# A change to a kernel

A Trainium2 kernel in raw Bass. Each change is traced through the code before it is run; then its result is given, and at the end why.

## The inputs

From the reference program:

~~~python
D_MODEL = 1024
BATCH = 1
SEQ = 128
DEPTH = 2
DEC_BATCH = 1
DEC_SEQ = 512
PAST_LEN = 128
GRID_W = 64
N_MIXERS = 2
N_MLA_LAYERS = (DEPTH + 1) // 2
N_NAT_LAYERS = DEPTH // 2
MLA_HEADS = 16
MLA_NOPE_DIM = 64
MLA_ROPE_DIM = 32
MLA_V_DIM = 64
MLA_Q_LORA = 384
MLA_KV_LORA = 256
MLA_IN_DIM = MLA_Q_LORA + MLA_KV_LORA + MLA_ROPE_DIM
MLA_SCALE = (MLA_NOPE_DIM + MLA_ROPE_DIM) ** -0.5
ROPE_THETA = 10000.0
NAT_HEADS = 16
NAT_HEAD_DIM = D_MODEL // NAT_HEADS
NAT_SCALE = NAT_HEAD_DIM ** -0.5
WIN_H = 8
WIN_W = 16
Q_COLS = WIN_W
K_COLS = 2 * WIN_W
N_COL_BLOCKS = GRID_W // Q_COLS
N_EXPERTS = 16
N_GROUPS = 4
EXPERTS_PER_GROUP = N_EXPERTS // N_GROUPS
TOPK_GROUPS = 1
TOP_K = 2
D_EXPERT = 256
Q_BLOCK = 128
NORM_EPS = 1e-6
NEG_INF = -1e30
kernel_name = 'hybrid_mla_natten_grouped_moe_diffusion_step'
~~~

The reference program's inputs, by name, type and shape:

~~~text
x_prompt: float32 [1, 128, 1024]
x_sample: float32 [1, 512, 1024]
cache_mla_ckv: float32 [1, 1, 128, 256]
cache_mla_krope: float32 [1, 1, 128, 32]
cache_nat_k: float32 [1, 1, 128, 16, 64]
cache_nat_v: float32 [1, 1, 128, 16, 64]
c: float32 [1, 1024]
c_ctx: float32 [1024]
w_ada: float32 [2, 1024, 6144]
b_ada: float32 [2, 6144]
norm_mix: float32 [2, 1024]
norm_ffn: float32 [2, 1024]
norm_final: float32 [1024]
mla_w_in: float32 [1, 1024, 672]
mla_q_norm: float32 [1, 384]
mla_w_uq: float32 [1, 384, 1536]
mla_kv_norm: float32 [1, 256]
mla_w_ukv: float32 [1, 256, 2048]
mla_w_o: float32 [1, 1024, 1024]
nat_w_qkv: float32 [1, 1024, 3072]
nat_rpb: float32 [1, 16, 15, 31]
nat_w_o: float32 [1, 1024, 1024]
w_router: float32 [1024, 16]
router_bias: float32 [16]
moe_w_gate: float32 [2, 16, 1024, 256]
moe_w_up: float32 [2, 16, 1024, 256]
moe_w_down: float32 [2, 16, 256, 1024]
~~~

## The kernel

This version passes the check below. Parts that the changes do not touch are left out, as marked.

~~~python
from contextlib import ExitStack
import numpy as np
import concourse.bass as bass
from concourse import mybir
F32 = mybir.dt.float32
I32 = mybir.dt.int32
U32 = mybir.dt.uint32
ALU = mybir.AluOpType
ACT = mybir.ActivationFunctionType
AXX = mybir.AxisListType.X
P = 128
D = 1024
KD = D // P
NT = 5
CTX = 4
TOK = NT * P
DEPTH = 2
# ... lines 18 to 35 left out
MAXT = E + XTILES
TILES = MAXT + 2
STAT = E - 1
# ... lines 39 to 65 left out
        at = C_MASK + n * LOCAL
# ... lines 67 to 89 left out
def build(nc, a, o):
    with ExitStack() as ctx:
# ... lines 92 to 96 left out
        X = sb("resid", NT * D)
        W = sb("weights", 3 * 4096)
        HT = sb("ht", KD * TOK)
        R = sb("rows", 6 * D)
# ... lines 101 to 105 left out
        adab = sb("ada_bias", 2 * P)
        latG = sb("latG", QL + KVL)
        st = sb("stats", 160)
        rt = sb("route", 1340 + 96)
        rti = sb("slot_of", 6 * NT, P, U32)
        rtx = sb("tiles", 32, 1, I32)
        wrt = sb("wrouter", KD * E)
        info = sb("info", 30)
        PS = ctx.enter_context(nc.psum_tensor("PS", [P, 8 * 512], F32))
        mod = modT[:, :].rearrange("p (x c k) -> p x c k", x=2, c=2)
        ident = const[:, C_ID:C_ID + P]
        ones = const[:, C_ONE:C_ONE + 1].to_broadcast([P, P])
        tri = const[:, C_TRI:C_TRI + P]
        def x_(t):
            return X[:, t * D:(t + 1) * D]
# ... lines 121 to 127 stand in the diff
            assert off + n <= 20480
            v = BIG[:, off:off + n]
            return v if k is None else v.rearrange("p (k n) -> p k n", k=k)
        def bank(b, n=512, at=0):
            return PS[:, b * 512 + at:b * 512 + at + n]
        hT = HT[:, :].rearrange("p (k t) -> p k t", k=KD)
        OT = hT
        HB = [big(7296 + i * D, D) for i in range(NT)]
        HM = [big(5120 + i * D, D) for i in range(NT)]
        tmpw = [big(13824 + i * 512, 512) for i in range(2)]
        lat = big(7680, NT * IN_DIM, NT)
        q = big(0, 7680, NT)
        kTh = [big(7680 + i * 768, 768) for i in range(4)]
        qTh = [big(10752 + i * 640, 640) for i in range(4)]
        mv = big(13824, 6144, 6)
        krw = big(19968, 192, 6)
        cqT = R[:, 0:1920].rearrange("p (k t) -> p k t", k=3)
        ckvT = R[:, 1920:3456].rearrange("p (k t) -> p k t", k=2)
        Pm = [[R[:, 3456 + (2 * i + j) * 640:3456 + (2 * i + j + 1) * 640] for j in range(2)] for i in range(2)]
        PTm = [R[:, 0:1280], rt[:, 0:1280]]
        ckc = R[:, 5376:5632]
# ... lines 149 to 157 left out
        biasb = [R[:, i * 1152:(i + 1) * 1152].rearrange("p (v k) -> p v k", v=3) for i in range(4)]
        Pn = [[W[:, 4096 + (2 * i + j) * 384:4096 + (2 * i + j + 1) * 384] for j in range(2)] for i in range(3)]
        PTn = [[W[:, 6400 + (2 * i + j) * 384:6400 + (2 * i + j + 1) * 384] for j in range(2)] for i in range(2)]
# ... lines 161 to 164 left out
        actT = big(13312, DE, 2)
        yb = [big(13568 + i * D, D) for i in range(2)]
        grow = big(512, D)
        last_tok = big(1536, 15)
        moved_tok = big(1552, 13)
        last = big(1568, 26).rearrange("p (x n) -> p x n", x=2)
        moved = big(1600, 22).rearrange("p (x n) -> p x n", x=2)
        first_tok = big(1632, 1)
        tok_at, gate_at = info[:, 0:STAT], info[:, STAT:2 * STAT]
# ... lines 174 to 188 left out
        GU = [big(2304, 4096), big(15616, 4096), W[:, 0:4096], W[:, 4096:8192], HT[:, 0:4096]]
        DN = [W[:, 8192:10240], W[:, 10240:12288], R[:, 0:2048], R[:, 2048:4096]]
        gfin = HT[:, 4096:4096 + D]
# ... lines 192 to 199 left out
        NORMS = ("m0", "f0", "m1", "f1", "fin")
        n_sd, n_rs, n_ha, n_hd, n_tr, n_ta, n_td = (sem(f"norm_{n}") for n in (
            "sqrt", "rstd", "scaled", "h_dve", "transposed", "hT_act", "hT_dve"))
        n_st = sem("norm_stored")
        STORED = ("f0", "f1", "fin")
        def stored(norm):
            return 16 * NT * (2, 4, 5)[STORED.index(norm)]
        def upto(norm, tiles):
            return NORMS.index(norm) * NT + tiles
        def hcol(norm, tiles):
            return upto(norm, tiles) + (3 if norm != "m0" else 0)
        def plain(norm, tiles):
            return ("m0", "m1", "fin").index(norm) * NT + tiles
        def hrow(norm, tiles):
            return STORED.index(norm) * NT + tiles
# ... lines 215 to 217 left out
        m_mm, m_b, m_cp, m_st, m_tr, m_md = (sem(f"ada_{n}") for n in ("products", "bias_in", "rows", "stored", "transposed", "columns"))
# ... lines 219 to 243 left out
        rr_lt, rr_lc, rr_lg, rr_sg, rr_m, rr_cnt, rr_tot, rr_tab, rr_hot, rr_info = (sem(n) for n in (
            "logitsT_parts", "logitsT_copied", "logits", "scores", "choice", "ranks", "choices_summed", "tile_table", "first_slots", "first_info"))
        u_in = [sem(f"expert_gateup_in{i}") for i in range(5)]
        d_in = [sem(f"expert_down_in{i}") for i in range(4)]
        DNS = (4, 4, 3, 3)
        e_gw, e_dw, e_gi, e_ys = ([[sem(f"moe{l}_{n}{i}") for i in range(2)] for l in range(DEPTH)] for n in (
            "gateup_in", "down_in", "rows_in", "y_stored"))
        e_tab, e_next = ([sem(f"moe{l}_{n}") for l in range(DEPTH)] for n in ("tables_ready", "last_tiles_moved"))
        c_in = [sem(f"x_back{t}") for t in range(NT)]
        (e_tr, e_ta, e_td, e_gu, e_sg, e_ga, e_ac, e_at, e_ae, e_dn, e_gr, e_yd) = (
            [sem(f"moe{l}_{n}") for l in range(DEPTH)] for n in (
                "rowsT", "rowsT_act", "rowsT_dve", "gateup", "sigmoid", "silu", "acts", "actsT", "actsT_sbuf",
                "down", "gate_rows", "y_rows"))
        s_out = sem("outputs")
        e_gate = sem("gather_may_start")
# ... lines 259 to 268 stand in the diff
            return i if i < 4 else i - 8
        def row_rank(i):
            return i - 4 if i < 12 else i - 8
        def ada_bank(i):
            return 2 if 12 <= i < 16 else 3 if 4 <= i < 12 else 6 + i % 2
        def ada_out_at(i):
            return ada_bank(i) * 512 + (128 if 4 <= i < 12 else 0)
        def mod_at(i):
            return 2 * 512 + P if i >= 12 else 4 * 512 + i % 2 * P
        def source(what, l, j):
            return a["ada"][l, j] if what == "ada" else a["ukv"] if what == "ukv" else a[what][j]
        def w_rank(g, n):
            every = SLOTS_[0] + SLOTS_[1]
            at = n + g * len(SLOTS_[0])
            return every[:at].count(every[at])
        def w_slot(what, l=0, j=0):
            g = 0 if (what, l, j) in LOADS[0] else 1
            n = LOADS[g].index((what, l, j))
            return SLOTS_[g][n], w_rank(g, n)
        def w_wait(eng, what, l=0, j=0):
            slot, r = w_slot(what, l, j)
            eng.wait_ge(w_in[slot], 16 * (r + 1))
            return slot
        block = ctx.enter_context(nc.Block())
        @block.sync
        def _(sp):
            sp.dma_start(vecs[0:16, :], a["cond"]).then_inc(s_vec, 16)
            sp.dma_start(const[:, :], a["const"][:, 0:NCONST]).then_inc(s_const, 16)
            def static_load(g, n):
                if w_rank(g, n):
                    sp.wait_ge(w_used[SLOTS_[g][n]], w_rank(g, n))
                src = source(*LOADS[g][n])
                slot = SLOTS_[g][n]
                if slot == 3:
                    half = src.shape[1] // 2
                    sp.dma_start(R[:, 0:half], src[:, 0:half]).then_inc(w_in[slot], 16)
                    sp.dma_start(R[:, half:2 * half], src[:, half:]).then_inc(w_half, 16)
                else:
                    sp.dma_start(w_place(slot, src.shape[1]), src).then_inc(w_in[slot], 16)
            for n in range(len(LOADS[0])):
                if n == 1:
                    sp.wait_ge(b_in[2], 16)
                static_load(0, n)
                if LOADS[0][n] == ("ada", 1, 0):
# ... lines 313 to 324 left out
            for l in range(DEPTH):
# ... lines 326 to 328 left out
                def load_dn(n):
                    b = n % 4
                    sp.dma_start(DN[b], a["down"][l][n]).then_inc(d_in[b], 16)
                def static_done(slot):
                    return sum(x.count(slot) for x in SLOTS_[:l + 1])
# ... lines 334 to 345 left out
                load_dn(0)
                if l == 0:
                    load_dn(1)
                sp.wait_ge(e_gi[l][1], 16)
                if l == 1:
                    load_dn(1)
                sp.wait_ge(w_used[0], static_done(0))
                load_gu(2)
                sp.wait_ge(e_gi[l][0], 16)
                sp.wait_ge(n_hd, 2 * hrow(f"f{l}", NT))
                load_dn(2)
                if l == 0:
                    sp.wait_ge(w_used[1], static_done(1))
                    load_gu(3)
                load_dn(3)
                sp.wait_ge(rr_lg, NT * (l + 1))
                load_gu(4)
# ... lines 363 to 371 stand in the diff
                    free = sp.value_load(rtx[0:1, bass.ds(i + MAXT, 1)], min_val=11, max_val=21)
                    for j in range(2):
                        dn = sp.value_load(rtx[0:1, bass.ds(i * 2 + (STAT - 1 + j), 1)], min_val=0, max_val=E - 1)
                        gu = sp.value_load(rtx[0:1, bass.ds(i * 2 + (STAT + j), 1)], min_val=0, max_val=E - 1)
                        sp.wait_ge(e_dn[l], free + j)
# ... lines 377 to 392 stand in the diff
                            sp.wait_ge(c_in[NT - 1], 16)
                            for h in range(4):
                                bias_in_head(h)
            sp.wait_ge(s_out, 16 * 3)
            sp.wait_ge(ko_out, 16)
        @block.gpsimd
        def _(pool):
            chain = [0]
            def link(ins):
                chain[0] += 1
                ins.then_inc(s_pool, 1)
                pool.wait_ge(s_pool, chain[0])
            def spread(dst, l, cond, m, sm):
                pool.dma_start(dst, bass.AP(modD.tensor, ((l * 2 + cond) * 48 + m) * P, [[0, P], [1, D]])).then_inc(sm, 16)
            def rows_in(s, l, m):
# ... lines 408 to 432 left out
            for v, (d0, d1) in enumerate(((0, 31), (7, 23))):
                for r in range(ROWS):
                    ins = pool.tensor_scalar(toep[:, v, r, TOEP - 16 - d1:TOEP - 16 - d0, :], rpbr[:, 31 - d1:31 - d0, 7 - r:15 - r], -1.0, None, ALU.mult)
# ... lines 436 to 451 left out
            def rotate(src, dst, t, nh):
# ... lines 453 to 456 left out
                link(pool.tensor_tensor(tm[0], x1, cs, ALU.mult))
                link(pool.tensor_tensor(tm[1], x2, sn, ALU.mult))
                link(pool.tensor_tensor(tm[2], x1, sn, ALU.mult))
                link(pool.tensor_tensor(tm[3], x2, cs, ALU.mult))
# ... lines 461 to 470 left out
            pool.nop().then_inc(l_qr, 1)
# ... lines 472 to 476 left out
            pool.nop().then_inc(l_qr, 1)
# ... lines 478 to 508 left out
            for l in range(DEPTH):
# ... lines 510 to 519 left out
                def rows_of(token, par):
                    pool.indirect_dma_start(gat[par], None, hD[l], bass.IndirectOffsetOnAxis(
                        ap=token.bitcast(U32), axis=0)).then_inc(e_gi[l][par], 16)
                pool.wait_ge(n_st, stored(s))
                pool.wait_ge(n_tr, upto(s, NT))
                pool.wait_ge(rr_info, 2 * l + 1)
                rows_of(first_tok, 1)
                pool.wait_ge(rr_info, 2 * l + 2)
                rows_of(tok_at[:, 2:3], 0)
                def add_rows(token, par):
                    pool.indirect_dma_start(xD[l], bass.IndirectOffsetOnAxis(ap=token.bitcast(U32), axis=0),
                                            yb[par], None, compute_op=ALU.add).then_inc(e_ys[l][par], 16)
                def last_token(n):
                    return last_tok[:, n:n + 1]
                def add_static(n):
                    pool.wait_ge(e_yd[l], n + 1)
                    if n:
                        pool.wait_ge(e_ys[l][(n - 1) % 2], 16 * ((n - 1) // 2 + 1))
                    add_rows(tok_at[:, n:n + 1], n % 2)
                for n in range(3, STAT + 2):
                    if n == STAT:
                        pool.wait_ge(e_tab[l], 1)
                    pool.wait_ge(e_tr[l], n - 1)
                    rows_of(tok_at[:, n:n + 1] if n < STAT else last_token(n - STAT + 3), n % 2)
                    if n >= 4:
                        add_static(n - 4)
                add_static(STAT - 2)
                if l == 1:
                    pool.wait_ge(rr_lg, NT * 2)
                    pool.dma_start(gfin, bass.AP(a["gfin"].tensor, 0, [[0, P], [1, D]])).then_inc(r_ab, 16)
                pool.wait_ge(rr_tab, l + 1)
                trips = pool.value_load(rtx[0:1, 31:32], min_val=1, max_val=5)
                with pool.Fori(0, trips) as i:
                    for par in range(2):
                        pool.wait_ge(e_gi[l][par], i * 16 + 16 * 8)
                        pool.wait_ge(e_ys[l][par], i * 16 + 16 * 7)
                    pool.nop().then_inc(e_gate, 1)
                    pool.tensor_copy(moved_tok, last_tok[:, 2:15]).then_inc(e_next[l], 1)
                    pool.wait_ge(e_next[l], i * 2 + 1)
                    pool.nop().then_inc(e_gate, 1)
                    pool.tensor_copy(last_tok[:, 0:13], moved_tok).then_inc(e_next[l], 1)
# ... lines 561 to 573 stand in the diff
                add_rows(last_token(2), 0)
        @block.tensor
        def _(pe):
            def release(what, l=0, j=0):
                if w_used[w_slot(what, l, j)[0]] is not None:
                    pe.nop().then_inc(w_used[w_slot(what, l, j)[0]], 1)
            def transpose(dst, src, n=P):
                return pe.transpose(dst, src, const[0:n, C_ID:C_ID + n])
            def ada(l, j):
                i = l * 12 + (FRONT.index(j) if l * 12 + j < 4 else j)
                if i >= 2:
                    pe.wait_ge(m_cp, i if 4 <= i <= 16 else i - 1)
                if 13 <= i < 16:
                    pe.wait_ge(m_md, col_rank(i))
                slot = w_wait(pe, "ada", l, j)
                w = w_(slot, KD, 512)
                for k in range(KD):
                    if slot == 3 and k == KD // 2:
                        pe.wait_ge(w_half, 16)
                    for g in range(4):
                        ins = pe.matmul(PS[32 * g:32 * g + 2, ada_out_at(i):ada_out_at(i) + P], condT[:, 2 * k:2 * k + 2],
                                        w[:, k, g * P:(g + 1) * P], start=(k == 0), stop=(k == KD - 1))
                ins.then_inc(m_mm, 1)
                pe.wait_ge(m_mm, i + 1)
                release("ada", l, j)
# ... lines 599 to 660 left out
            def first_rows(l, tiles, halves=(0, 1)):
                for t in tiles:
# ... lines 663 to 705 left out
            ada(0, FRONT[0])
# ... lines 707 to 712 left out
            ada(0, FRONT[1])
            x_transposes("m0", 4)
            mod_transpose(1)
            for p in (2, 3):
                ada(0, FRONT[p])
                mod_transpose(p)
            w = [w_(w_wait(pe, "win", 0, j), KD, 336) for j in range(1)]
            for u, (t, j) in enumerate(WIN):
# ... lines 721 to 725 left out
                if u in (4, 5, 7, 9):
                    lat_transposes((4, 5, 7, 9).index(u))
# ... lines 728 to 836 left out
            for w in range(NW + 2):
                if w < NW:
# ... lines 839 to 847 left out
                    if i == (1 if p else 0):
                        if w:
                            pe.wait_ge(a_ex, 2 * w)
                        ada(0, 4 + p)
# ... lines 852 to 871 left out
            def out_projection(l):
# ... lines 873 to 876 left out
                for t in range(NT):
# ... lines 878 to 903 left out
                    if l == 0 and t < 4:
                        ada(1, t)
# ... lines 906 to 916 left out
                first_rows(l, (NT - 1,)).then_inc(e_tr[l], 1)
                first_tokens(l)
                totals(l)
            def moe(l):
                trips = None
                def rows_T(par, gi):
                    pe.wait_ge(e_gi[l][par], gi)
                    for c in range(KD):
                        ins = transpose(bank(3, P, c * P), gat[par][:, c * P:(c + 1) * P])
                    ins.then_inc(e_tr[l], 1)
                def gateup(b, w_in_, w_ready, rows_ready):
                    pe.wait_ge(w_in_, w_ready)
                    pe.wait_ge(e_ta[l], rows_ready)
                    pe.wait_ge(e_td[l], rows_ready)
                    w = GU[b].rearrange("p (k n) -> p k n", k=KD)
                    for k in range(KD):
                        ins = pe.matmul(bank(0), gatT[:, k, :], w[:, k, :], start=(k == 0), stop=(k == KD - 1))
                    ins.then_inc(e_gu[l], 1)
                def acts_T(ready):
                    pe.wait_ge(e_ac[l], ready)
# ... lines 937 to 943 stand in the diff
                        pe.wait_ge(e_yd[l], free)
# ... lines 945 to 951 stand in the diff
                    if n == 0:
                        tile_tables(l)
                    if n < STAT - 1:
                        rows_T((n + 1) % 2, 16 * (n // 2 + 1))
                    if n:
                        b = (n - 1) % 4
                        down(b, d_in[b], 16 * (DNS[b] * l + (n - 1) // 4 + 1), n, n - 1 or None)
                    acts_T(n + 1)
                pe.wait_ge(rr_tab, l + 1)
                trips = pe.value_load(rtx[0:1, 31:32], min_val=1, max_val=5)
                with pe.Fori(0, trips) as i:
                    rows_T(1, i * 16 + 16 * 8)
                    for j in range(2):
                        gateup(j, e_gw[l][j], i * 16 + 16, i * 2 + (STAT + 1 + j))
                        if j == 0:
# ... lines 967 to 973 stand in the diff
            out_projection(0)
            moe(0)
            def v_unit(u):
# ... lines 977 to 983 stand in the diff
            for u, (t, j) in enumerate(WIN):
                if u == 2:
                    wv.append(w_(w_wait(pe, "qkv", 0, 5), KD, 512))
                pe.wait_ge(n_ta, hcol("m1", t + 1))
                pe.wait_ge(n_td, hcol("m1", t + 1))
# ... lines 989 to 996 stand in the diff
            pe.wait_ge(kc_in, 32)
            for c in range(KD):
                ins = transpose(bank(0, P, c * P), kcr[:, c * P:(c + 1) * P])
            ins.then_inc(kc_tr, 1)
            for n, u in enumerate(QK):
                if n % 4 == 0:
                    w = w_(w_wait(pe, "qkv", 0, u // 4), KD, 512)
                if n == 1:
                    pe.wait_ge(kc_ta, 1)
                    pe.wait_ge(kc_td, 1)
                if n >= 2:
                    pe.wait_ge(qk_ea if n % 2 == 0 else qk_ed, n // 2)
                b = (2, 0)[n % 2]
                m = u % 4
# ... lines 1011 to 1014 left out
                if n % 4 == 3:
                    pe.wait_ge(qk_mm, n + 1)
                    release("qkv", 0, u // 4)
                if n in ADA_QK:
                    ada(1, 8 + ADA_QK.index(n))
# ... lines 1020 to 1089 left out
        def _(act):
# ... lines 1091 to 1095 left out
            def rms(s, t):
                i = NORMS.index(s)
# ... lines 1098 to 1102 left out
            def f_stage(l):
                s = f"f{l}"
                def store(t):
                    act.wait_ge(n_hd, 2 * hrow(s, t + 1))
                    act.dma_start(hD[l][t * P:(t + 1) * P, :], HB[t]).then_inc(n_st, 16)
# ... lines 1108 to 1119 left out
                for t in range(NT):
# ... lines 1121 to 1130 left out
                    act.dma_start(xD[l][t * P:(t + 1) * P, :], x_(t)).then_inc(n_st, 16)
# ... lines 1132 to 1141 left out
            def norm_fin():
                for t in range(NT + 2):
# ... lines 1144 to 1146 left out
                    if t >= 2:
                        v = t - 2
                        act.wait_ge(n_ha, plain("fin", v + 1))
                        act.dma_start(o["y"][v * P:(v + 1) * P, :], HB[v]).then_inc(n_st, 16)
                act.wait_ge(n_st, stored("fin"))
# ... lines 1152 to 1174 left out
            junk = R[:, 5632:5632 + QL]
# ... lines 1176 to 1273 left out
            def moe(l):
                def rows_T(ready, b=3):
                    act.wait_ge(e_tr[l], ready)
                    act.activation(gatT[:, 0:4, :], bank(b).rearrange("p (c n) -> p c n", c=4), ACT.Copy).then_inc(e_ta[l], 1)
                def sigmoid(ready, free):
                    act.wait_ge(e_gu[l], ready)
                    if free is not None:
                        act.wait_ge(e_ga[l], free)
                    act.activation(sig, bank(0, DE), ACT.Sigmoid).then_inc(e_sg[l], 1)
                act.wait_ge(n_st, stored(f"f{l}"))
                rows_T(1, 4)
                for n in range(STAT):
                    sigmoid(n + 1, n or None)
                    if n < STAT - 1:
                        rows_T(n + 2)
                act.wait_ge(rr_tab, l + 1)
                trips = act.value_load(rtx[0:1, 31:32], min_val=1, max_val=5)
                with act.Fori(0, trips) as i:
                    rows_T(i * 2 + (STAT + 1))
                    for j in range(2):
                        sigmoid(i * 2 + (STAT + 1 + j), i * 2 + (STAT + j))
                        if j == 0:
                            rows_T(i * 2 + (STAT + 2))
                warm(ACT.Sqrt)
                act.wait_ge(e_ys[l][0], trips * 16 + 16 * 8)
                act.wait_ge(e_ys[l][1], trips * 16 + 16 * 7)
                for t in range(NT):
                    act.dma_start(x_(t), xD[l][t * P:(t + 1) * P, :]).then_inc(c_in[t], 16)
            f_stage(0)
            moe(0)
            def v_out(u):
                act.wait_ge(g_mm, AT_MM["vproj"] + u + 1)
                t, j = WIN[u]
                act.activation(nv[:, t, j * 512:(j + 1) * 512], bank(4), ACT.Copy).then_inc(g_ea, 1)
            for t in range(NT + 1):
                if t < NT:
                    act.wait_ge(c_in[t], 16)
                    rms("m1", t)
                if t >= 1:
                    v = t - 1
                    act.wait_ge(n_tr, upto("m1", v + 1))
                    for k in range(4):
                        ins = act.activation(hT[:, k, v * P:(v + 1) * P], bank(2 * (v % 2), P, k * P), ACT.Identity,
                                             scale=mod[:, 1, v // CTX, k:k + 1], bias=mod[:, 0, v // CTX, k:k + 1])
                    ins.then_inc(n_ta, 1)
                if t == 3:
                    v_out(0)
            for u in (2, 4, 6, 8):
                v_out(u)
# ... lines 1323 to 1352 left out
        def _(dve):
# ... lines 1354 to 1358 left out
            def tt(dst, x, y, op):
                return dve.tensor_tensor(dst, x, y, op)
            def rstd(s, t):
                i = NORMS.index(s)
# ... lines 1363 to 1365 left out
            def norm_fin():
                i = NORMS.index("fin")
                rs = st[:, 50 + 5 * i:55 + 5 * i]
                for t in range(NT):
# ... lines 1370 to 1373 left out
                    dve.scalar_tensor_tensor(out=HB[t], in0=x_(t), scalar=rs[:, t:t + 1], in1=gfin, op0=ALU.mult, op1=ALU.mult).then_inc(n_ha, 1)
            def mod_copy(i):
                dve.wait_ge(m_mm, i + 1)
# ... lines 1377 to 1381 left out
            def mod_columns(i):
# ... lines 1383 to 1389 left out
                ins = tt(dst, src, vecT[:, at + 4 * j:at + 4 * j + 4].unsqueeze(1).to_broadcast([P, 2, 4]), ALU.add)
                if j >= 2:
                    link(ins)
                    gain = vecT[:, at + 16 + k0:at + 20 + k0].unsqueeze(1).to_broadcast([P, 2, 4])
                    ins = dve.scalar_tensor_tensor(out=dst, in0=dst, scalar=1.0, in1=gain, op0=ALU.add, op1=ALU.mult)
                ins.then_inc(m_md, 1)
            def ada_rows(i):
                dve.wait_ge(m_mm, i + 1)
# ... lines 1398 to 1402 left out
                ins = tt(modrow[:, :], PS[:, ada_out_at(i):ada_out_at(i) + P], adab[:, 0:P], ALU.add)
                if i % 12 in (8, 9):
                    link(ins)
                    ins = dve.scalar_tensor_tensor(out=modrow[:, :], in0=modrow[:, :], scalar=1.0, in1=adab[:, P:2 * P], op0=ALU.add, op1=ALU.mult)
# ... lines 1407 to 1413 left out
            tt(condT[:, :].rearrange("p (k c) -> p c k", c=2), vecT[:, 0:16].rearrange("p (c k) -> p c k", c=2),
               st[:, 144:160].rearrange("p (c k) -> p c k", c=2), ALU.mult).then_inc(s_cond, 1)
            def x_scaled(t):
                rstd("m0", t)
                dve.wait_ge(n_rs, t + 1)
                dve.tensor_scalar(HB[t], x_(t), st[:, 50 + t:51 + t], None, ALU.mult).then_inc(n_ha, 1)
# ... lines 1420 to 1422 left out
            def modulated(ks):
                for c0, c1 in ((0, 256), (256, 512), (512, 640)):
                    for k in ks:
                        c = c0 // 512
                        h = hT[:, k, c0:c1]
                        ins = dve.tensor_scalar(h, h, mod[:, 1, c, k:k + 1], mod[:, 0, c, k:k + 1], ALU.mult, ALU.add)
# ... lines 1429 to 1463 left out
            def lat_norm(t):
# ... lines 1465 to 1471 left out
                for (c0, c1), i in (((0, QL), at), ((QL, QL + KVL), at + 1)):
                    dve.scalar_tensor_tensor(out=lat[:, t, c0:c1], in0=lat[:, t, c0:c1], scalar=st[:, i:i + 1],
                                             in1=latG[:, c0:c1], op0=ALU.mult, op1=ALU.mult).then_inc(l_n, 1)
# ... lines 1475 to 1477 left out
            def q_store(u):
                dve.wait_ge(g_mm, AT_MM["uq"] + u + 1)
                n, t = divmod(u, NT)
                dve.tensor_scalar(q[:, t, n * 384:(n + 1) * 384], bank(5, 384), MLA_SCALE, None, ALU.mult).then_inc(g_ed, 1)
# ... lines 1482 to 1527 left out
            def o_out(l, w):
# ... lines 1529 to 1532 left out
                tt(ot, ot, PS[:, RB:RB + P], ALU.mult).then_inc(a_o, 1)
# ... lines 1534 to 1557 left out
            def tables_out(l):
                dve.wait_ge(rr_cnt, 8 * l + 8)
                spare = const[:, C_SPARE:C_SPARE + 1]
                toks, gates = bank(6, TILES), bank(6, TILES, TILES)
                dve.tensor_scalar(tok_at.bitcast(U32), toks[:, 0:STAT], spare, 2048.0, ALU.min, ALU.add).then_inc(rr_info, 1)
                link(dve.tensor_copy(gate_at, gates[:, 0:STAT]))
                for at in (last_tok[:, 2:15], last[:, 0]):
                    dve.tensor_scalar(at.bitcast(U32), toks[:, STAT - 1:], spare, 2048.0, ALU.min, ALU.add)
                dve.tensor_copy(last[:, 1], gates[:, STAT - 1:]).then_inc(e_tab[l], 1)
            def f_stage(l):
                s = f"f{l}"
                i = NORMS.index(s)
# ... lines 1570 to 1581 left out
                ext, base = (rt[:, 1000 + 16 * n:1016 + 16 * n] for n in range(2))
# ... lines 1583 to 1589 left out
                def x_half(t, j):
                    u = 2 * t + j
                    dve.wait_ge(g_mm, AT_MM[f"wo{l}"] + u + 1)
                    tt(tmpw[j], bank(4 + j), row(4 + t // CTX)[:, j * 512:(j + 1) * 512], ALU.mult).then_inc(g_ed, 1)
                    dve.wait_ge(g_ed, AT_ED[f"wo{l}"] + u + 1)
                    xs = x_(t)[:, j * 512:(j + 1) * 512]
                    ins = tt(xs, xs, tmpw[j], ALU.add)
                    if j == 1:
                        ins.then_inc(x_rdy, 1)
                def h_rows(t):
# ... lines 1600 to 1603 left out
                    for j in range(2):
                        n = slice(j * 512, (j + 1) * 512)
                        link(dve.scalar_tensor_tensor(out=HB[t][:, n], in0=x_(t)[:, n], scalar=rs[:, t:t + 1], in1=row(t // CTX)[:, n],
                                                      op0=ALU.mult, op1=ALU.mult))
                        tt(HB[t][:, n], HB[t][:, n], row(2 + t // CTX)[:, n], ALU.add).then_inc(n_hd, 1)
# ... lines 1609 to 1611 left out
                def groups(t):
# ... lines 1613 to 1615 left out
                    link(tt(bi[:, t, :], sc[:, t, :], rt[:, 1320:1336], ALU.add))
                    b = bi[:, t, :].rearrange("p (g q j) -> p g q j", q=2, j=2)
                    h4, l4 = (v.rearrange("p (g q) -> p g q", q=2) for v in (hi, lo))
                    tt(h4, b[:, :, :, 0], b[:, :, :, 1], ALU.max)
                    link(tt(l4, b[:, :, :, 0], b[:, :, :, 1], ALU.min))
                    tt(g_a, h4[:, :, 0], h4[:, :, 1], ALU.max)
                    tt(g_b, h4[:, :, 0], h4[:, :, 1], ALU.min)
                    link(tt(g_c, l4[:, :, 0], l4[:, :, 1], ALU.max))
                    link(tt(g_b, g_b, g_c, ALU.max))
                    link(tt(g_a, g_a, g_b, ALU.add))
                def first_max(dst, v, n, minus):
                    link(reduce(mx, v, ALU.max))
                    link(dve.scalar_tensor_tensor(out=key[:, 0:n], in0=v, scalar=mx, in1=first[:, 0:n], op0=ALU.is_equal, op1=ALU.mult))
# ... lines 1629 to 1633 left out
                def choose(t):
                    first_max(gm, g_a, G4, True)
                    m = ms[:, t, :]
                    link(dve.scalar_tensor_tensor(out=m.rearrange("p (g j) -> p g j", j=4), in0=gm.unsqueeze(2).to_broadcast([P, G4, 4]), scalar=-NEG,
                                                  in1=bi[:, t, :].rearrange("p (g j) -> p g j", j=4), op0=ALU.mult, op1=ALU.add))
                    for c in range(2):
                        first_max(oh[c][:, t, :], m, E, False)
                        if c == 0:
                            link(dve.scalar_tensor_tensor(out=m, in0=oh[0][:, t, :], scalar=3 * NEG, in1=m, op0=ALU.mult, op1=ALU.add))
                    ins = tt(M[:, t, :], oh[0][:, t, :], oh[1][:, t, :], ALU.add)
                    if t in (0, NT - 1):
                        ins.then_inc(rr_m, 1)
                    else:
                        link(ins)
                        tt(upto_M[t], upto_M[t - 1], M[:, t, :], ALU.add).then_inc(rr_m, 1)
                def first_places(t):
                    dve.wait_ge(rr_cnt, 8 * l + max(t + 1, 2))
                    link(dve.scalar_tensor_tensor(out=u2[:, t], in0=rank[:, t, 0:2], scalar=1.0, in1=M[:, t, 0:2], op0=ALU.add, op1=ALU.mult))
# ... lines 1652 to 1683 left out
                tt(upto_M[NT - 1], upto_M[NT - 2], M[:, NT - 1, :], ALU.add).then_inc(rr_tot, 1)
                link(tt(tm, oh[0], sc, ALU.mult))
                link(reduce(sm[4], tm, ALU.add))
                link(tt(tm, oh[1], sc, ALU.mult))
                link(reduce(sm[5], tm, ALU.add))
                dve.wait_ge(n_st, stored(s))
                dve.wait_ge(e_tr[l], 1)
                dve.tensor_copy(gatT[:, 4:8, :], bank(5).rearrange("p (c n) -> p c n", c=4)).then_inc(e_td[l], 1)
                info_out(l)
                link(tt(sm[6], sm[4], sm[5], ALU.add))
                link(dve.reciprocal(sm[7], sm[6]))
                for c in range(2):
                    tt(sm[10 + c], sm[4 + c], sm[7], ALU.mult)
                dve.wait_ge(rr_cnt, 8 * l + 7)
                w3 = wide[:, 0:E * 4].rearrange("p (e j) -> p e j", j=4)
                link(tt(w3, total.unsqueeze(2).to_broadcast([P, E, 4]), rk[:, K_STEP:K_STEP + 4].unsqueeze(1).to_broadcast([P, E, 4]), ALU.is_gt))
                link(reduce(ext, w3, ALU.add))
                w4 = wide.rearrange("p (e f) -> p e f", f=E)
                link(tt(w4, rk[:, K_LT:K_LT + E * E].rearrange("p (e f) -> p e f", f=E), ext.unsqueeze(1).to_broadcast([P, E, E]), ALU.mult))
                link(reduce(base, w4, ALU.add))
                incl = rt[:, 1032:1048]
                tt(incl, base, ext, ALU.add)
                link(dve.scalar_tensor_tensor(out=base, in0=base, scalar=float(P), in1=rk[:, K_BASE:K_BASE + E], op0=ALU.mult, op1=ALU.add))
                link(dve.scalar_tensor_tensor(out=pos, in0=rank, scalar=float(P), in1=base.unsqueeze(1).to_broadcast([P, NT, E]),
                                              op0=ALU.is_ge, op1=ALU.mult))
                link(tt(pos, pos, rank, ALU.add))
                link(tt(pos, pos, const[:, C_E128:C_E128 + E].unsqueeze(1).to_broadcast([P, NT, E]), ALU.add))
                for c in range(2):
                    link(tt(tm, oh[c], pos, ALU.mult))
# ... lines 1713 to 1718 left out
                link(tt(in_tile, rk[:, K_IOTA:K_IOTA + TILES].unsqueeze(1).to_broadcast([P, n, TILES]),
                        at[:, 0:n].unsqueeze(2).to_broadcast([P, n, TILES]), ALU.is_equal))
                for c in range(2):
                    q = slice(c * NT, (c + 1) * NT)
                    tt(paid[:, q, 0], in_tile[:, q], pay2.unsqueeze(2).to_broadcast([P, NT, TILES]), ALU.mult)
                tt(paid[:, :, 1], in_tile, rt[:, 970:980].unsqueeze(2).to_broadcast([P, n, TILES]), ALU.mult)
                tt(place, rk[:, K_IOTA:K_IOTA + P].unsqueeze(1).to_broadcast([P, n, P]),
# ... lines 1726 to 1730 left out
                link(tt(cm, incl[0:1, :].unsqueeze(1).to_broadcast([1, XTILES, E]),
# ... lines 1732 to 1738 left out
            def moe(l):
                def rows_T(ready):
                    dve.wait_ge(e_tr[l], ready)
                    dve.tensor_copy(gatT[:, 4:8, :], bank(4).rearrange("p (c n) -> p c n", c=4)).then_inc(e_td[l], 1)
                def acts(gate, ready, free):
                    dve.wait_ge(e_sg[l], ready)
                    tt(sig, sig, bank(0, DE), ALU.mult).then_inc(e_ga[l], 1)
                    dve.wait_ge(e_ga[l], ready)
                    if free is not None:
                        dve.wait_ge(e_at[l], free)
                    dve.scalar_tensor_tensor(out=actv, in0=sig, scalar=gate, in1=bank(0, DE, DE),
                                             op0=ALU.mult, op1=ALU.mult).then_inc(e_ac[l], 1)
                def acts_T(ready):
                    dve.wait_ge(e_at[l], ready)
                    dve.tensor_copy(actT, bank(5, DE).rearrange("p (c n) -> p c n", c=2)).then_inc(e_ae[l], 1)
                def gate_rows(token, first, second):
                    tok = token.bitcast(U32)
                    dve.tensor_scalar(rs_[:, 120:121], tok, float(CTX * P), None, ALU.is_lt)
                    dve.tensor_scalar(rs_[:, 121:122], tok, float(CTX * P), None, ALU.is_ge).then_inc(e_gr[l], 1)
                    dve.wait_ge(e_gr[l], first)
# ... lines 1759 to 1771 stand in the diff
                    if n == 2:
                        dve.wait_ge(e_tab[l], 1)
                    acts(gate_at[:, n:n + 1], n + 1, n or None)
                    if n < STAT - 1:
                        rows_T(n + 2)
# ... lines 1777 to 1800 stand in the diff
                dve.wait_ge(g_mm, AT_MM["vproj"] + u + 1)
                t, j = WIN[u]
                dve.tensor_copy(nv[:, t, j * 512:(j + 1) * 512], bank(5)).then_inc(g_ed, 1)
            for t in range(NT + 1):
                if t < NT:
                    rstd("m1", t)
# ... lines 1807 to 1812 stand in the diff
                    for k in range(4, 8):
                        ins = dve.tensor_scalar(hT[:, k, v * P:(v + 1) * P], bank(2 * (v % 2) + 1, P, (k - 4) * P),
# ... lines 1815 to 1822 stand in the diff
            for n in range(16):
                if n % 2:
                    u = QK[n]
                    dve.wait_ge(qk_mm, n + 1)
                    if u < 8:
                        dve.tensor_scalar(qT[:, u, :], bank(0, 640), -NAT_SCALE, None, ALU.mult).then_inc(qk_ed, 1)
                    else:
                        dve.tensor_copy(kT[:, u - 8, :], bank(0, 640)).then_inc(qk_ed, 1)
                if n in ADA_QK:
                    ada_rows(20 + ADA_QK.index(n))
                if n == 8:
                    dve.wait_ge(kc_tr, 2)
                    dve.tensor_copy(kout[:, 512:], bank(5)).then_inc(kc_td, 1)
            for w in range(NW + 3):
                if w < NW:
# ... lines 1838 to 1868 left out
def kernel(**inputs):
# ... lines 1870 to 1879 left out
    down = a["moe_w_down"].reshape(DEPTH, E, 2, P, D).transpose(0, 1, 3, 2, 4)
# ... lines 1881 to 1884 left out
    arrays = {
# ... lines 1886 to 1889 left out
        "ada": np.stack([chunks(w, 512) for w in a["w_ada"]], 0),
# ... lines 1891 to 1894 left out
        "qkv": chunks(a["nat_w_qkv"][0], 512),
        "wo1": chunks(a["nat_w_o"][0], 512),
        "gu": gu.reshape(DEPTH, E, P, KD * 2 * DE),
        "down": down.reshape(DEPTH, E, P, 2 * D),
# ... lines 1899 to 1911 left out
    ins = {n[3:]: nc.dram_tensor(n, v.shape, F32, kind="ExternalInput").ap() for n, v in arrays.items()}
# ... lines 1913 to 1920 left out
~~~

## The check

Each version is built for the chip and then run in the instruction-level simulator with its race detector on. The run must end, and the outputs must be finite and agree with the reference within bounds. A version can fail by a data race, a semaphore race, a deadlock, NaN or inf, wrong values, a read of memory that it has not written, or a refusal by the build. The simulator fills memory that was never written with NaN and refuses most reads of bytes that still belong to an earlier tile.

## Change 1, to the kernel above

~~~diff
--- before.py
+++ after.py
@@ -121,7 +121,7 @@
         def row(i):
             return R[:, i * D:(i + 1) * D]
         def w_place(slot, n):
-            return R[:, 0:n] if slot == 3 else HT[:, 0:n] if slot == 4 else W[:, slot * 4096:slot * 4096 + n]
+            return R[:, 0:n] if slot == 3 else X[:, 0:n] if slot == 4 else W[:, slot * 4096:slot * 4096 + n]
         def w_(slot, k, n):
             return w_place(slot, k * n).rearrange("p (k n) -> p k n", k=k)
         def big(off, n, k=None):
@@ -259,10 +259,10 @@
         FRONT = (0, 2, 1, 3)
         LOADS = [[("ada", 0, j) for j in FRONT] + [("win", 0, 0), ("win", 0, 1), ("uq", 0, 0), ("uq", 0, 1), ("ukv", 0, 0)]
                  + [("ada", 0, j) for j in range(4, 12)] + [("wo0", 0, 0), ("wo0", 0, 1)] + [("ada", 1, j) for j in range(4)],
-                 [("qkv", 0, 4), ("ada", 1, 4), ("ada", 1, 5), ("qkv", 0, 5), ("ada", 1, 6), ("ada", 1, 7)] + [("qkv", 0, 2), ("qkv", 0, 3)]
+                 [("ada", 1, 4), ("qkv", 0, 4), ("qkv", 0, 5), ("ada", 1, 5), ("ada", 1, 6), ("ada", 1, 7)] + [("qkv", 0, 2), ("qkv", 0, 3)]
                  + [("ada", 1, 8), ("ada", 1, 9), ("qkv", 0, 0), ("ada", 1, 10), ("ada", 1, 11), ("qkv", 0, 1), ("wo1", 0, 0), ("wo1", 0, 1)]]
         SLOTS_ = [[0, 1, 2, 3, 0, 1, 2, 0, 2] + [0, 1] * 4 + [0, 1] + [2] * 4,
-                  [1, 0, 4, 2, 0, 0, 1, 2, 0, 0, 1, 0, 0, 2, 0, 2]]
+                  [4, 1, 2, 0, 0, 0, 1, 2, 0, 0, 1, 0, 0, 2, 0, 2]]
         def in_columns(i):
             return i % 12 < 4
         def col_rank(i):
@@ -363,9 +363,11 @@
                 for n in range(5, STAT):
                     sp.wait_ge(e_gu[l], n - 4)
                     load_gu(n)
-                    if n < STAT:
-                        sp.wait_ge(e_dn[l], n - 4)
-                        load_dn(n - 1)
+                    sp.wait_ge(e_dn[l], n - 4)
+                    load_dn(n - 1)
+                    if l == 0 and n == 8:
+                        sp.wait_ge(n_st, stored("f0"))
+                        static_load(1, 0)
                 sp.wait_ge(rr_tab, l + 1)
                 trips = sp.value_load(rtx[0:1, 31:32], min_val=1, max_val=5)
                 with sp.Fori(0, trips) as i:
@@ -377,16 +379,13 @@
                         sp.dma_start(DN[2 + j], a["down"][l][bass.ds(dn, 1)]).then_inc(e_dw[l][j], 16)
                         sp.wait_ge(e_gu[l], free + (j + 1))
                         sp.dma_start(GU[j], a["gu"][l][bass.ds(gu, 1)]).then_inc(e_gw[l][j], 16)
-                if l == 0:
-                    sp.wait_ge(e_gu[l], STAT)
-                    for n in range(3):
-                        static_load(1, n)
                 sp.wait_ge(e_dn[l], trips * 2 + (STAT - 2))
                 last = sp.value_load(rtx[0:1, bass.ds(trips * 2 + (STAT - 1), 1)], min_val=0, max_val=E - 1)
                 sp.dma_start(DN[2], a["down"][l][bass.ds(last, 1)]).then_inc(e_dw[l][0], 16)
                 if l == 0:
+                    static_load(1, 1)
                     sp.wait_ge(c_in[2], 16)
-                    for n in range(3, len(LOADS[1])):
+                    for n in range(2, len(LOADS[1])):
                         static_load(1, n)
                         if n == 8:
                             sp.wait_ge(s_toepd, 16)
@@ -561,13 +560,13 @@
                     pool.wait_ge(e_next[l], i * 2 + 2)
                     pool.nop().then_inc(e_gate, 1)
                     for j in range(2):
-                        pool.wait_ge(e_tr[l], i * 2 + (STAT + 1 + j))
-                        pool.nop().then_inc(e_gate, 1)
-                        rows_of(last_token(3 + j), 1 - j)
                         pool.wait_ge(e_yd[l], i * 2 + (STAT + j))
                         pool.wait_ge(e_ys[l][1 - j], i * 16 + (112, 128)[j])
                         pool.nop().then_inc(e_gate, 1)
                         add_rows(last_token(j), j)
+                        pool.wait_ge(e_tr[l], i * 2 + (STAT + 1 + j))
+                        pool.nop().then_inc(e_gate, 1)
+                        rows_of(last_token(3 + j), 1 - j)
                 pool.wait_ge(e_yd[l], trips * 2 + STAT)
                 pool.wait_ge(e_ys[l][1], trips * 16 + 16 * 7)
                 pool.nop().then_inc(e_gate, 1)
@@ -937,7 +936,7 @@
                     for c in range(2):
                         ins = transpose(bank(5, P, c * P), actv[:, c * P:(c + 1) * P])
                     ins.then_inc(e_at[l], 1)
-                def down(b, w_in_, w_ready, tiles, free):
+                def down(b, w_in_, w_ready, tiles, free, out=1):
                     pe.wait_ge(w_in_, w_ready)
                     pe.wait_ge(e_ae[l], tiles)
                     if free is not None:
@@ -945,7 +944,7 @@
                     w = DN[b].rearrange("p (k n) -> p k n", k=2)
                     for n in range(2):
                         for k in range(2):
-                            ins = pe.matmul(bank(1 + n), actT[:, k, :], w[:, k, n * 512:(n + 1) * 512], start=(k == 0), stop=(k == 1))
+                            ins = pe.matmul(bank(out + n), actT[:, k, :], w[:, k, n * 512:(n + 1) * 512], start=(k == 0), stop=(k == 1))
                     ins.then_inc(e_dn[l], 1)
                 for n in range(STAT):
                     gateup(n % 5, u_in[n % 5], 16 * (3 * l + n // 5 + 1), n + 1)
@@ -967,7 +966,7 @@
                             rows_T(j, i * 16 + 16 * 8)
                         down(2 + j, e_dw[l][j], i * 16 + 16, i * 2 + (STAT + j), i * 2 + (STAT - 1 + j))
                         acts_T(i * 2 + (STAT + 1 + j))
-                down(2, e_dw[l][0], trips * 16 + 16, trips * 2 + STAT, trips * 2 + (STAT - 1))
+                down(2, e_dw[l][0], trips * 16 + 16, trips * 2 + STAT, None, 3)
                 pe.wait_ge(e_dn[l], trips * 2 + STAT)
                 pe.wait_ge(e_ta[l], trips * 2 + STAT)
                 pe.wait_ge(e_td[l], trips * 2 + STAT)
@@ -977,7 +976,6 @@
                 t, j = WIN[u]
                 gemm_unit("vproj", u, 512, KD, lambda k: hT[:, k, t * P:(t + 1) * P], lambda k: wv[j][:, k, :])
             ada(1, 4)
-            ada(1, 5)
             x_transposes("m1", 0)
             x_transposes("m1", 1)
             wv = [w_(w_wait(pe, "qkv", 0, 4), KD, 512)]
@@ -989,8 +987,8 @@
                 v_unit(u)
                 if u < 3:
                     x_transposes("m1", u + 2)
-                if u in (7, 9):
-                    ada(1, 6 + (7, 9).index(u))
+                if u in (5, 7, 9):
+                    ada(1, 5 + (5, 7, 9).index(u))
                 if u >= 8:
                     pe.wait_ge(g_mm, AT_MM["vproj"] + u + 1)
                     release("qkv", 0, u - 4)
@@ -1759,13 +1757,13 @@
                     dve.tensor_scalar(grow, row(4), rs_[:, 120:121], None, ALU.mult).then_inc(e_gr[l], 1)
                     dve.wait_ge(e_gr[l], second)
                     dve.scalar_tensor_tensor(out=grow, in0=row(5), scalar=rs_[:, 121:122], in1=grow, op0=ALU.mult, op1=ALU.add).then_inc(e_gr[l], 1)
-                def y_out(ready, gates, par, free):
+                def y_out(ready, gates, par, free, b=1):
                     dve.wait_ge(e_dn[l], ready)
                     dve.wait_ge(e_gr[l], gates)
                     if free is not None:
                         dve.wait_ge(e_ys[l][par], free)
-                    tt(yb[par][:, 0:512], bank(1), grow[:, 0:512], ALU.mult)
-                    tt(yb[par][:, 512:], bank(2), grow[:, 512:], ALU.mult).then_inc(e_yd[l], 1)
+                    tt(yb[par][:, 0:512], bank(b), grow[:, 0:512], ALU.mult)
+                    tt(yb[par][:, 512:], bank(b + 1), grow[:, 512:], ALU.mult).then_inc(e_yd[l], 1)
                 dve.wait_ge(r_g, 32 * (2 * l + 2))
                 tables_out(l)
                 for n in range(STAT):
@@ -1777,24 +1775,30 @@
                     if n:
                         y_out(n, 3 * n, (n - 1) % 2, (n - 1) // 2 * 16 or None)
                     acts_T(n + 1)
-                    gate_rows(tok_at[:, n:n + 1], 3 * n + 1, 3 * n + 2)
+                    if n < STAT - 1:
+                        gate_rows(tok_at[:, n:n + 1], 3 * n + 1, 3 * n + 2)
+                base = 3 * (STAT - 1)
                 trips = dve.value_load(rtx[0:1, 31:32], min_val=1, max_val=5)
                 with dve.Fori(0, trips) as i:
                     rows_T(i * 2 + (STAT + 1))
+                    dve.wait_ge(e_gr[l], i * 8 + base)
+                    gate_rows(last[:, 0, 0:1], i * 8 + (base + 1), i * 8 + (base + 2))
                     for j in range(2):
                         at = 1 + j
-                        dve.wait_ge(e_gr[l], i * 8 + 3 * STAT)
                         acts(last[:, 1, at:at + 1], i * 2 + (STAT + 1 + j), i * 2 + (STAT + j))
                         if j == 0:
                             rows_T(i * 2 + (STAT + 2))
                         acts_T(i * 2 + (STAT + 1 + j))
-                        y_out(i * 2 + (STAT + j), i * 8 + 3 * (STAT + j), j, i * 16 + 16 * 7)
-                        gate_rows(last[:, 0, at:at + 1], i * 8 + (3 * (STAT + j) + 1), i * 8 + (3 * (STAT + j) + 2))
-                    dve.wait_ge(e_gr[l], i * 8 + (3 * STAT + 6))
+                        y_out(i * 2 + (STAT + j), i * 8 + (base + 3 + 3 * j), j, i * 16 + 16 * 7)
+                        if j == 0:
+                            gate_rows(last[:, 0, at:at + 1], i * 8 + (base + 4), i * 8 + (base + 5))
+                    dve.wait_ge(e_gr[l], i * 8 + (base + 6))
                     dve.tensor_copy(moved, last[:, :, 2:13]).then_inc(e_gr[l], 1)
-                    dve.wait_ge(e_gr[l], i * 8 + (3 * STAT + 7))
+                    dve.wait_ge(e_gr[l], i * 8 + (base + 7))
                     dve.tensor_copy(last[:, :, 0:11], moved).then_inc(e_gr[l], 1)
-                y_out(trips * 2 + STAT, trips * 8 + 3 * STAT, 0, trips * 16 + 16 * 7)
+                dve.wait_ge(e_gr[l], trips * 8 + base)
+                gate_rows(last[:, 0, 0:1], trips * 8 + (base + 1), trips * 8 + (base + 2))
+                y_out(trips * 2 + STAT, trips * 8 + (base + 3), 0, trips * 16 + 16 * 7, 3)
             f_stage(0)
             moe(0)
             def v_out(u):
@@ -1807,6 +1811,8 @@
                     dve.wait_ge(n_rs, upto("m1", t + 1))
                     at = 50 + 5 * NORMS.index("m1") + t
                     dve.tensor_scalar(HM[t], x_(t), st[:, at:at + 1], None, ALU.mult).then_inc(n_ha, 1)
+                if t == NT:
+                    v_out(1)
                 if t >= 1:
                     v = t - 1
                     dve.wait_ge(n_tr, upto("m1", v + 1))
@@ -1815,8 +1821,8 @@
                                                 mod[:, 1, v // CTX, k:k + 1], mod[:, 0, v // CTX, k:k + 1], ALU.mult, ALU.add)
                     ins.then_inc(n_td, 1)
             for n, u in enumerate((1, 3, 5, 7, 9)):
-                v_out(u)
                 if n >= 1:
+                    v_out(u)
                     ada_rows(15 + n)
             dve.wait_ge(kc_tr, 1)
             dve.tensor_copy(kcT[:, 4:8, :], bank(1).rearrange("p (c n) -> p c n", c=4)).then_inc(kc_td, 1)
~~~

### Trace

1. Hunks in order.
- `w_place`: slot 4 moves from `HT[:, 0:n]` to `X[:, 0:n]`, which for n = 4096 is resid tiles 0 to 3.
- `LOADS[1]`/`SLOTS_[1]`: `("ada",1,4)` comes first, in slot 4; qkv4 slot 1, qkv5 slot 2, ada5/6/7 slot 0.
- SP static loop: at l = 0, n = 8, a wait on `n_st`, then `static_load(1, 0)`.
- SP after the loop: the `e_gu` wait and three static loads go; `static_load(1, 1)` comes after the last DN load, the rest start at n = 2.
- Pool loop: `add_rows` now precedes `rows_of`; semaphores `e_yd`, `e_ys`, `e_tr`.
- PE `down`: new `out`; the last call writes PSUM banks 3 and 4 with no `e_yd` wait.
- PE v section: `ada(1, 5)` moves to u = 5.
- DVE `y_out` takes a bank; `gate_rows` moves, with `e_gr` renumbered around `base`.
- DVE `v_out(1)` moves before the hT write of tile 4.

2. Slots. Both lists have 16 entries: ada4→4, qkv4→1, qkv5→2, ada5→0, ada6→0, ada7→0, qkv2→1, qkv3→2, with the tail unchanged. Slot 4 is used once, so `w_rank` is 0 and `static_load(1, 0)` has no `w_used` wait. The wait placed for it is `sp.wait_ge(n_st, stored("f0"))`, which is 16·5·2 = 160: five hD and five xD stores.

3. Is X free when ada4 lands? Each xD store reads `x_(t)`; each hD store waits on `n_hd`, which follows the linked DVE read of `x_(t)`. At 160 the printed X users of f0 are complete. That start closes.

4. Who writes X next? ACT's `moe(0)` ends with `act.wait_ge(e_ys[l][0], trips * 16 + 16 * 8)`, `act.wait_ge(e_ys[l][1], trips * 16 + 16 * 7)`, then `act.dma_start(x_(t), xD[l]...)` for t = 0..4. Tiles 0 to 3 are exactly the bytes of slot 4. Does any wait put these DMAs after PE's read of ada4? The last `e_ys[0]` increment comes from `add_rows(last_token(2), 0)`, gated by `e_yd` ≥ trips·2+15. That comes from DVE's final `y_out`, gated by `e_dn` ≥ trips·2+15, which is PE's final `down`.

5. PE's program after that `down` is the waits on `e_dn`, `e_ta`, `e_td`, then after `moe(0)` the call `ada(1, 4)`. Its matmuls read `w = w_(slot, KD, 512)`, now X[:, 0:4096]. They come later in PE's stream than the last `e_dn` increment, on which the write-back depends. The chain down → y_out → add → `e_ys` → x DMA contains no event later than that `down`. `ada(1, 4)` increments `m_mm` and perhaps `w_used[4]`; ACT's printed block has no wait on either between `rows_T` and the x loads, and no left-out lines stand there. So PE reading weights in X and the ACT DMA writing resid there are unordered.

6. Does SP's own write order itself? The ada4 load increments `w_in[4]`, awaited by `w_wait` in `ada(1, 4)` only. The x write-back does not follow that wait either. The Trainium skill's DMA page says nothing orders DMAs across engines except completion semaphores. Under the old placement ada5 lay in HT, and hT was written only after `n_tr` of `x_transposes`, which followed `ada(1, 5)` on PE; X has no such guard.

7. Pool loop. `e_gi` enters at 8·16 = 128 on both parities, meeting PE's `i*16 + 16*8`. At i = 0, j = 0 the add waits `e_yd` 15, needing PE's `down` j = 0, which needs those gathers and nothing later from Pool. `rows_of` then waits `e_tr` 16, already reached by PE's first `rows_T`. At j = 1 it is 16 and 17. The last trip does the same with 2 more per trip. No cycle; add order stays chained by `e_ys`.

8. `e_gr`. Fourteen static `gate_rows` give 42 = base. Trip 0: wait 42, three increments to 45, `y_out` j = 0 waits 45; second call to 48, `y_out` j = 1 waits 48; copies 49 and 50. The next trip waits 42+8 = 50. The final call runs from `trips*8+42` to +45. Tokens: `last[0]` is tile 14, used by the first `y_out`; `last[1]` is tile 15; a shift by 2 leaves tile 16 at 0. All agree.

9. Banks. The last `down` writes 3 and 4. Their earlier readers are ACT/DVE `rows_T`; the last trip's `gateup(1, ...)` waited on `e_ta` and `e_td` ≥ 2·trips+15, so those reads ended. Final `y_out` reads 3 and 4. It precedes `HM[1]` on DVE, but whether `x_transposes("m1", 1)` waits on that lies in left-out lines, so nothing is charged to it.

10. SP late loads. `static_load(1, 1)` overwrites GU[3], last read by gateup 13. It follows the wait `e_dn` ≥ trips·2+13, at least 15, above the 14 static downs, so that read is over. Slot 2 covers DN[0] and DN[1], also done at 14. Slot 0 is GU[2], last read at n = 12. These close.

11. v section. `ada(1, 5)` is i = 17 and waits `m_cp` 16. DVE's `ada_rows(17)` follows `v_out(5)`, and PE issues ada5 after unit 5. DVE's early `v_out(1)` needs unit 1, which PE issues before `x_transposes("m1", 3)`. No cycle shows.

12. The counts and PSUM moves hold, so the fault in steps 4 to 6 is the only one found. It needs no special schedule: the ordering edge is absent for every value of trips, and the read comes just when the write-back is near. Overwritten weights could also give wrong values, but the race detector sees the unordered accesses first. Forecast: a data race on X between the ada4 weights (SP's load or PE's read) and ACT's resid load.

Verdict before the run: it fails with a data race (chance of passing: 5 in 100).

### Result

The version failed with a data race.

~~~text
RaceCondition: Single-core race (core 0)
WRITE(resid) without proper synchronization with prior op READ(resid) which is PE instruction #2398, but this WRITE is only synchronized with PE instructions through #2397. The current op is SDMA packets on HWDGE queue of Activation (qActDynamicHW) engines 0,1,2,3,4,5,6,7,8,9,10,11,12,13,14,15 (#15 on engine 0).
Prior Instruction I-4833 :  PE Matmult wait:S[w_in4]>=16 out=[dt.float32@PS_set+3072:[[4096, 2], [1, 128]]] in=[dt.float32@resid_set:[[5120, 128], [1, 128]], dt.float32@condT_set:[[16, 128], [1, 2]]] start_tensor_calc=True stop_tensor_calc=False tile_size=(128, 32) tile_position=(0, 0) 
Current Instruction I-8339 : ACT DMACopy wait:S[moe0_y_stored1]>=R[Activation_tmp_8336] out=[dt.float32@resid_set:[[5120, 128], [1, 1024]]] in=[dt.float32@xrows0_set:[[1024, 128], [1, 1024]]] queue=qActDynamicHW mode=Copy oob_is_err=True cce_op=AluOpType.bypass single_packet=False ant_dge_precooked=True  update:S[x_back0]+=16
~~~

## Trying a fix

Steps 4 to 6 found this fault: PE #2398, waiting `w_in4` and writing PS+3072 (bank 6), is a read of `resid` by `ada(1, 4)`; ACT's `x_back0` load is ordered only through #2397. ACT needs `m_mm` at 17, which also orders SP's load.

~~~diff
--- before.py
+++ after.py
@@ -1296,4 +1296,6 @@
                 act.wait_ge(e_ys[l][0], trips * 16 + 16 * 8)
                 act.wait_ge(e_ys[l][1], trips * 16 + 16 * 7)
+                if l == 0:
+                    act.wait_ge(m_mm, 17)
                 for t in range(NT):
                     act.dma_start(x_(t), xD[l][t * P:(t + 1) * P, :]).then_inc(c_in[t], 16)
~~~

`ada(1, 4)` has i = 16, so its last matmul raises `m_mm` to 17, after PE's wait on `w_in[4]`; resid loads then follow both read and weight load. The new risk is a deadlock, but that product needs SP's early load and, likely, `m_cp` 16 from earlier rows, not `c_in`. Later `m_mm` increments follow PE's own wait for 17. A hidden second fault in the v section remains possible. Chance of passing: 87 in 100.

The patched version passed the check.

The run confirms the missing edge and shows no deadlock; the patched version was not run on a chip. The patch cures the fault and keeps the whole change. It gives up the refill's overlap with `ada(1, 4)`, for `x_(4)` too, which lies outside slot 4. The forecast's source for `m_cp` 16 was a marked guess at left-out lines. The moved banks and `e_gr` counts passed only together.

## Why change 1 failed

The rule comes from the code: bytes may be refilled only after their last reader is done, and work that precedes that reader does not stand for it. Before the change slot 4 was in `HT`, which the refill of X did not touch. The Trainium skill's overview page calls unsynced concurrent access to one memory a real hazard, so a chip could multiply by resid rows (not run).

The trace in hindsight. The forecast was right. Steps 4 and 5 decided it and hold. The message does not name step 6's write against write; the wait on `m_mm` orders that pair too, because PE had waited for the weights.



Step 9 left `x_transposes` open on left-out lines. The patched version keeps those banks and passed, which settles that point for the simulator only.

To carry over. When a weight slot moves into a buffer that another engine later refills, check that the refill waits for the last reader of the weights, not merely for the earlier work that produced the refill's data.
